# A change to a kernel

A Trainium2 kernel in Tile. Each change is traced through the code before it is run; then its result is given, and at the end why.

## The inputs

From the reference program:

~~~python
D_MODEL = 1024
BATCH = 1
SEQ = 2048
DEPTH = 1
DELTA_HEAD_DIM = 128
DELTA_WIDTH = D_MODEL // 2
N_DELTA_HEADS = DELTA_WIDTH // DELTA_HEAD_DIM
SHORT_CONV = 5
CHUNK = 64
POOL_WINDOWS = (2, 4, 8, 16)
N_POOL_GROUPS = len(POOL_WINDOWS)
POOL_WIDTH = D_MODEL - DELTA_WIDTH
POOL_GROUP_DIM = POOL_WIDTH // N_POOL_GROUPS
MIX_WIDTH = DELTA_WIDTH + POOL_WIDTH
IN_COLS = 4 * DELTA_WIDTH + 4 * N_DELTA_HEADS + POOL_WIDTH
N_EXPERTS = 16
EC_CAPACITY = 2
EXPERT_FF = 2 * D_MODEL
RMS_EPS = 1e-6
kernel_name = 'hybrid_deltanet_pool_ecmoe_encoder'
_drawn_inputs = setup_inputs
def setup_inputs(seed: int = 0) -> dict:
    key = jax.random.key(seed)
    ks = jax.random.split(key, 20)
    H = N_DELTA_HEADS
    nrm = lambda k, shape, fan_in: jax.random.normal(k, shape, jnp.float32) * (fan_in ** -0.5)
    gain = lambda k, shape: 1.0 + 0.02 * jax.random.normal(k, shape, jnp.float32)
    def dt_bias(k):
        dt = jnp.exp(jax.random.uniform(k, (DEPTH, H), jnp.float32, math.log(1e-3), math.log(1e-1)))
        return dt + jnp.log(-jnp.expm1(-dt))
    return {
        'x': jax.random.normal(ks[0], (BATCH, SEQ, D_MODEL), jnp.float32),
        'norm_mix_w': gain(ks[1], (DEPTH, D_MODEL)),
        'w_in': nrm(ks[2], (DEPTH, D_MODEL, IN_COLS), D_MODEL),
        'conv_w': nrm(ks[3], (DEPTH, SHORT_CONV, 3 * DELTA_WIDTH), SHORT_CONV),
        'a_log_fwd': jnp.log(jax.random.uniform(ks[4], (DEPTH, H), jnp.float32, 1.0, 16.0)),
        'dt_bias_fwd': dt_bias(ks[5]),
        'a_log_bwd': jnp.log(jax.random.uniform(ks[6], (DEPTH, H), jnp.float32, 1.0, 16.0)),
        'dt_bias_bwd': dt_bias(ks[7]),
        'head_norm_w': gain(ks[8], (DEPTH, DELTA_HEAD_DIM)),
        'pool_w': nrm(ks[9], (DEPTH, N_POOL_GROUPS, POOL_GROUP_DIM, POOL_GROUP_DIM), POOL_GROUP_DIM),
        'pool_scale': gain(ks[10], (DEPTH, POOL_WIDTH)),
        'w_out': nrm(ks[11], (DEPTH, MIX_WIDTH, D_MODEL), MIX_WIDTH),
        'norm_ffn_w': gain(ks[12], (DEPTH, D_MODEL)),
        'router_w': nrm(ks[13], (DEPTH, D_MODEL, N_EXPERTS), D_MODEL),
        'expert_w_gate': nrm(ks[14], (DEPTH, N_EXPERTS, D_MODEL, EXPERT_FF), D_MODEL),
        'expert_w_up': nrm(ks[15], (DEPTH, N_EXPERTS, D_MODEL, EXPERT_FF), D_MODEL),
        'expert_w_down': nrm(ks[16], (DEPTH, N_EXPERTS, EXPERT_FF, D_MODEL), EXPERT_FF),
        'norm_final_w': gain(ks[17], (D_MODEL,)),
    }
def setup_inputs(seed=0):
    import zlib
    import numpy as np
    out = dict(_drawn_inputs(seed))
    spreads = {}
    factors = {'norm_mix_w': 3.033,
     'a_log_fwd': 3.184,
     'head_norm_w': 5.873,
     'pool_scale': 4.106,
     'norm_ffn_w': 4.433,
     'norm_final_w': 2.876}
    for name, (base, spread) in spreads.items():
        noise = np.random.default_rng([zlib.crc32(name.encode()), seed]).standard_normal(out[name].shape)
        drawn = base * np.exp(spread * noise) if base else spread * noise
        out[name] = __import__('jax').numpy.asarray(drawn.astype(out[name].dtype))
    for name, factor in factors.items():
        out[name] = (out[name] * factor).astype(out[name].dtype)
    return out
~~~

## The kernel

This version passes the check below. Parts that the changes do not touch are left out, as marked.

~~~python
from contextlib import ExitStack
import concourse.bass as bass
import concourse.tile as tile
from concourse import mybir
F32 = mybir.dt.float32
F32R = mybir.dt.float32r
BF = mybir.dt.bfloat16
I32 = mybir.dt.int32
AF = mybir.ActivationFunctionType
OP = mybir.AluOpType
AX = mybir.AxisListType
P = 128
T, D = 2048, 1024
H, DH = 4, 128
NT = T // P
KD = D // P
NE, CAP, FF = 16, 256, 2048
EPS = 1e-6
WINDOWS = (2, 4, 8, 16)
PAD = 8
SPLIT = 7
def split3(nc, ps, lhs, rhs, first, last):
    (lh, ll), (rh, rl) = lhs, rhs
    nc.tensor.matmul(ps, lh, rh, start=first, stop=False)
    nc.tensor.matmul(ps, lh, rl, start=False, stop=False)
    nc.tensor.matmul(ps, ll, rh, start=False, stop=last)
class Kernel:
    def __init__(self, nc, tc, ins, out):
        self.nc, self.tc, self.out = nc, tc, out
        self.i = ins
    def dram(self, pool, name, shape, dt=F32):
        t = pool.tile(shape, dt, name=name)
        return t
    def constants(self, c):
        nc = self.nc
        jp = c.tile([P, P], F32, name="jp")
        nc.gpsimd.iota(jp, pattern=[[1, P]], base=0, channel_multiplier=-1,
                       allow_small_or_imprecise_dtypes=True)
        self.ident = c.tile([P, P], F32, name="ident")
        nc.vector.tensor_scalar(self.ident, jp, 0.0, None, op0=OP.is_equal)
        self.upto, self.after = [], []
        for d, (ge, lt) in enumerate(((OP.is_ge, OP.is_lt), (OP.is_le, OP.is_gt))):
            u = c.tile([P, P], F32, name=f"upto{d}")
            nc.vector.tensor_scalar(u, jp, 0.0, None, op0=ge)
            a = c.tile([P, P], F32R, name=f"after{d}")
            nc.vector.tensor_scalar(a, jp, 0.0, None, op0=lt)
            self.upto.append(u)
            self.after.append(a)
        self.ones = c.tile([P, P], F32, name="ones")
        nc.vector.memset(self.ones, 1.0)
        self.bmask = c.tile([P, 4, 32], F32, name="bmask")
        nc.vector.memset(self.bmask, 0.0)
        for b in range(4):
            nc.vector.memset(self.bmask[32 * b:32 * b + 32, b], 1.0)
        self.mhalf = c.tile([P, 64], F32, name="mhalf")
        nc.vector.memset(self.mhalf, -0.5)
        self.half = c.tile([P, 64], F32, name="half")
        nc.vector.memset(self.half, 0.5)
    def rsqrt(self, out, ss, scale, eps, shape_like=None):
        nc = self.nc
        n = out.shape[-1]
        nc.gpsimd.tensor_scalar(out, ss, scale, eps, op0=OP.mult, op1=OP.add)
        nc.gpsimd.tensor_tensor(out, out, self.mhalf[:, :n], op=OP.pow)
    def phase1(self, ctx, keep, dr):
        nc, tc, i = self.nc, self.tc, self.i
        E = ctx.enter_context
        xt = E(tc.tile_pool(name="xt", bufs=2))
        wp = E(tc.tile_pool(name="wp", bufs=2))
        cv = E(tc.tile_pool(name="cv", bufs=1))
        ns = E(tc.tile_pool(name="ns", bufs=1))
        mm = E(tc.tile_pool(name="mm", bufs=2, space=bass.MemoryType.PSUM))
        tr = E(tc.tile_pool(name="tr", bufs=2, space=bass.MemoryType.PSUM))
        kk = E(tc.tile_pool(name="kk", bufs=4, space=bass.MemoryType.PSUM))
        xs_ctx = ExitStack()
        xs = xs_ctx.enter_context(tc.tile_pool(name="xs", bufs=2))
        x2 = i["x"][0]
        w_in = i["w_in"][0]
        nw = xs.tile([P, D], F32, name="nw", bufs=1)
        nc.sync.dma_start(nw, bass.AP(tensor=i["norm_mix_w"].tensor, offset=i["norm_mix_w"].offset,
                                      ap=[[0, P], [1, D]]))
        cw = keep.tile([P, 12, 5], F32, name="cw")
        nc.scalar.dma_start(cw, i["conv_w"])
        nc.vector.tensor_scalar(cw, cw, 0.5, None, op0=OP.mult)
        dtb = keep.tile([P, 2, H], F32, name="dtb")
        alog = keep.tile([P, 2, H], F32, name="alog")
# ... lines 86 to 89 left out
        ea = keep.tile([P, 2, H], F32, name="ea")
        nc.scalar.activation(ea, alog, AF.Exp)
        nc.vector.tensor_scalar(ea, ea, -1.0, None, op0=OP.mult)
        sm = self.sm = {}
        for nm in ("g", "bt"):
            sm[nm] = keep.tile([P, NT, 2, H], F32, name="s_" + nm)
        for nm in ("ssk", "ssq", "rk2", "nk", "rq"):
            sm[nm] = keep.tile([P, NT, H], F32, name="s_" + nm)
        for nm in ("neg", "eg", "b2ek", "el"):
            sm[nm] = keep.tile([P, 2, NT, H], F32, name="s_" + nm)
        sm["gh"] = keep.tile([P, NT, 2, H], F32R, name="s_gh")
        sm["gl"] = keep.tile([P, NT, 2, H], F32, name="s_gl")
        sm["b2"] = keep.tile([P, NT, 2, H], F32, name="s_b2")
        xh, xl = {}, {}
        xin = {}
        def x_load(blk):
            xb = xin[blk] = self.big.tile([P, 4, D], F32, name="xin", tag="big", bufs=2)
            for t in range(4):
                tok = blk * 4 + t
                xr = xb[:, t]
                nc.sync.dma_start(xr, x2[tok * P:tok * P + P, :])
                sq = xs.tile([P, D], BF, name="sq", bufs=1)
                ss = xs.tile([P, 1], F32, name="ss")
                nc.scalar.activation(sq, xr, AF.Square, accum_out=ss)
                rs = xs.tile([P, 1], F32, name="rs")
                self.rsqrt(rs, ss, 1.0 / D, EPS)
                nc.vector.scalar_tensor_tensor(xr, xr, rs, nw, op0=OP.mult, op1=OP.mult)
        def x_block(blk):
            xh[blk] = xt.tile([P, KD, 512], F32R, name="xh")
            xl[blk] = xt.tile([P, KD, 512], F32R, name="xl")
            for t in range(4):
                for q in range(2):
                    pt = tr.tile([P, 512], F32, name="tr")
                    for k in range(4):
                        nc.tensor.transpose(pt[:, k * P:k * P + P],
                                            xin[blk][:, t, (q * 4 + k) * P:(q * 4 + k + 1) * P], self.ident)
                    oh = xh[blk][:, q * 4:q * 4 + 4, t * P:t * P + P]
                    ol = xl[blk][:, q * 4:q * 4 + 4, t * P:t * P + P]
                    pv = pt.rearrange("p (k c) -> p k c", k=4)
                    nc.scalar.copy(oh, pv)
                    nc.vector.tensor_tensor(ol, pv, oh.bitcast(F32), op=OP.subtract)
        def w_chunk(col, n=P):
            raw = wp.tile([P, KD, P], F32, name="wr")
            nc.sync.dma_start(raw[:, :, :n], w_in[:, col:col + n].rearrange("(k p) c -> p k c", p=P))
            hi = wp.tile([P, KD, P], F32R, name="wh", bufs=3)
            lo = wp.tile([P, KD, P], F32R, name="wl", bufs=3)
            nc.scalar.copy(hi[:, :, :n], raw[:, :, :n])
            nc.gpsimd.tensor_tensor(lo[:, :, :n], raw[:, :, :n], hi[:, :, :n].bitcast(F32), op=OP.subtract)
            return hi, lo
        def project(w, blk, n=P):
            ps = mm.tile([P, 512], F32, name="mm")
            for k in range(KD):
                split3(nc, ps[:n], (w[0][:, k, :n], w[1][:, k, :n]), (xh[blk][:, k], xl[blk][:, k]),
                       k == 0, k == KD - 1)
            return ps
        def decays(half):
            raw = wp.tile([P, KD, P], F32, name="wr")
            nc.sync.dma_start(raw[:, :, :16], w_in[:, 2048:2064].rearrange("(k p) c -> p k c", p=P))
            w = wp.tile([P, KD, P], F32R, name="wh", bufs=3)
            nc.vector.tensor_copy(w[:, :, :16], raw[:, :, :16])
            nc.vector.tensor_tensor(w[:, :, 16:32], raw[:, :, :16], w[:, :, :16].bitcast(F32), op=OP.subtract)
            ab = ns.tile([P, 8, 16], F32, name="ab")
            pa = tr.tile([P, 8, 32], F32, name="tr")
            for bb in range(2):
                blk = half * 2 + bb
                ps = mm.tile([P, 512], F32, name="mm")
# ... lines 156 to 159 left out
                abT = ns.tile([32, 512], F32, name="abT", tag="gu", bufs=2)
# ... lines 161 to 167 left out
            a = ns.tile([P, 8, 2, H], F32, name="a_in")
            tmp = ns.tile([P, 8, 2, H], F32, name="a_tmp")
            e = ns.tile([P, 8, 2, H], F32, name="a_e")
            z = ns.tile([P, 8, 2, H], F32, name="a_z")
# ... lines 172 to 190 left out
            nc.vector.tensor_copy(sm["gh"][:, ts], g[:, ts])
            nc.vector.tensor_tensor(sm["gl"][:, ts], g[:, ts], sm["gh"][:, ts].bitcast(F32), op=OP.subtract)
            pg = kk.tile([P, 3, 2, 8, H], F32, name="kk")
            for d in range(2):
                for n, m in enumerate((self.upto[d], self.after[d].bitcast(F32), self.ones)):
                    nc.tensor.matmul(pg[:, n, d], m, g[:, ts, d], start=True, stop=True)
            nc.scalar.activation(sm["eg"][:, :, ts], pg[:, 0], AF.Exp)
            nc.scalar.activation(sm["b2ek"][:, :, ts], pg[:, 1], AF.Exp)
            nc.scalar.activation(sm["el"][:, :, ts], pg[:, 2], AF.Exp)
            nc.vector.tensor_scalar(sm["neg"][:, :, ts], sm["eg"][:, :, ts], -1.0, None, op0=OP.mult)
        tiles = [(0, SPLIT), (SPLIT, NT)]
        carry = cv.tile([P, 12, 130], F32, name="carry")
        def channel(ct, half):
            col = ct * P
            w = w_chunk(col)
            lo_, hi_ = tiles[half]
            n = (hi_ - lo_) * P
            pre = cv.tile([P, 1156], F32, name="pre", bufs=2)
            off = 2 if half == 0 else 130
            if half == 0:
                nc.gpsimd.memset(pre[:, 0:2], 0.0)
            else:
                nc.gpsimd.tensor_copy(pre[:, 0:130], carry[:, ct])
                nc.gpsimd.memset(pre[:, 1154:1156], 0.0)
            for bb in range(2):
                ps = project(w, half * 2 + bb)
                nc.scalar.copy(pre[:, off + bb * 512:off + bb * 512 + 512], ps)
            if half == 0:
                nc.gpsimd.tensor_copy(carry[:, ct], pre[:, 2 + SPLIT * P - 2:2 + 1024])
            acc = cv.tile([P, 1152], F32, name="acc")
            o = cv.tile([P, 1152], F32, name="cvo", bufs=2)
            hn = n // 2 // P * P
            for s, m in ((0, hn), (hn, n - hn)):
                nc.scalar.activation(acc[:, s:s + m], pre[:, s:s + m], AF.Copy, scale=cw[:, ct, 0:1])
                for tap in range(1, 5):
                    nc.vector.scalar_tensor_tensor(acc[:, s:s + m], pre[:, s + tap:s + tap + m],
                                                   cw[:, ct, tap:tap + 1], acc[:, s:s + m],
                                                   op0=OP.mult, op1=OP.add)
                nc.scalar.activation(o[:, s:s + m], acc[:, s:s + m], AF.Tanh)
                nc.vector.scalar_tensor_tensor(o[:, s:s + m], o[:, s:s + m], 1.0, acc[:, s:s + m],
                                               op0=OP.add, op1=OP.mult)
            kind, h = divmod(ct, 4)
            if kind < 2:
                dst = dr["qT"] if kind == 0 else dr["kT"]
                nc.sync.dma_start(
                    dst[lo_:hi_, :, h].rearrange("t p c -> p t c"),
                    o[:, :n].rearrange("p (t c) -> p t c", c=P))
            for t0 in range(lo_, hi_, 4):
                m = min(4, hi_ - t0)
                pt = tr.tile([P, 4, P], F32, name="tr")
                for t in range(m):
                    s = (t0 - lo_ + t) * P
                    nc.tensor.transpose(pt[:, t], o[:, s:s + P], self.ident)
                if kind == 2:
                    st = cv.tile([P, 4, P], F32, name="st", bufs=2)
                    nc.vector.tensor_tensor(st[:, :m], pt[:, :m],
                                            sm["nk"][:, t0:t0 + m, h:h + 1].to_broadcast([P, m, P]), op=OP.mult)
                    nc.sync.dma_start(dr["v"][t0:t0 + m, :, h].rearrange("t p c -> p t c"), st[:, :m])
                else:
                    if kind == 1:
                        st = cv.tile([P, 4, P], F32, name="st", bufs=2)
                        nc.vector.tensor_copy(st[:, :m], pt[:, :m])
                        nc.sync.dma_start(dr["k"][t0:t0 + m, :, h].rearrange("t p c -> p t c"), st[:, :m])
                    ssv = sm["ssk" if kind == 1 else "ssq"]
                    jk = cv.tile([P, P], BF, name="jk", bufs=2)
                    for t in range(m):
                        nc.scalar.activation(jk, pt[:, t], AF.Square, accum_out=ssv[:, t0 + t, h:h + 1])
        def gate_channel(ct, half):
            w = w_chunk(3 * 512 + ct * P)
            for bb in range(2):
                blk = half * 2 + bb
                ps = project(w, blk)
                th = cv.tile([P, 4, P], F32, name="th", bufs=2)
                tf = th.rearrange("p t c -> p (t c)")
                nc.scalar.activation(tf, ps, AF.Tanh, scale=0.5)
                nc.vector.scalar_tensor_tensor(tf, tf, 1.0, ps, op0=OP.add, op1=OP.mult)
                nc.vector.tensor_scalar(tf, tf, 0.5, None, op0=OP.mult)
                nc.sync.dma_start(dr["z"][blk * 4:blk * 4 + 4, :, ct].rearrange("t p c -> p t c"), th)
        def pool_channel(ct, half):
            w = w_chunk(4 * 512 + 16 + ct * P)
            for bb in range(2):
                blk = half * 2 + bb
                ps = project(w, blk)
                st = cv.tile([P, 4, P], F32, name="th", bufs=2)
                sf = st.rearrange("p t c -> p (t c)")
                nc.scalar.copy(sf, ps)
                nc.sync.dma_start(dr["u"][ct, :, blk * 512:blk * 512 + 512], sf)
        def key_norms(half):
            s = slice(*tiles[half])
            n = (tiles[half][1] - tiles[half][0]) * H
            f = lambda a: a[:, s].rearrange("p t h -> p (t h)")
            nc.vector.tensor_scalar(f(sm["ssk"]), f(sm["ssk"]), EPS, None, op0=OP.add)
            nc.gpsimd.tensor_tensor(f(sm["nk"]), f(sm["ssk"]), self.half[:, :n], op=OP.pow)
            nc.vector.reciprocal(f(sm["rk2"]), f(sm["ssk"]))
            for d in range(2):
                nc.vector.tensor_tensor(sm["b2"][:, s, d], sm["bt"][:, s, d], sm["rk2"][:, s], op=OP.mult)
                nc.vector.tensor_tensor(sm["b2ek"][:, d, s], sm["b2ek"][:, d, s], sm["b2"][:, s, d], op=OP.mult)
        nco = None
        def pair_tile(j):
            kt = ns.tile([P, H, P], F32, name="kt", bufs=2)
            qt = ns.tile([P, H, P], F32, name="qt", bufs=2)
            nc.sync.dma_start(kt, dr["kT"][j])
            nc.sync.dma_start(qt, dr["qT"][j])
            pk = kk.tile([P, H, P], F32, name="kk")
            pq = kk.tile([P, H, P], F32, name="kk")
            for h in range(H):
                nc.tensor.matmul(pk[:, h], kt[:, h], kt[:, h], start=True, stop=True)
            for h in range(H):
                nc.tensor.matmul(pq[:, h], kt[:, h], qt[:, h], start=True, stop=True)
            for d in range(2):
                pe = kk.tile([P, H, P], F32, name="kk")
                for n, gp in enumerate((sm["gh"].bitcast(F32), sm["gl"])):
                    gu = ns.tile([P, H, P], F32R, name="gu", bufs=2)
                    nc.gpsimd.tensor_tensor(gu, self.upto[d][:, None].to_broadcast([P, H, P]),
                                            gp[:, j, d][:, :, None].to_broadcast([P, H, P]), op=OP.mult)
                    nc.tensor.matmul(pe, self.after[d], gu, start=(n == 0), stop=(n == 1))
                ex = ns.tile([P, H, P], F32, name="ex", bufs=2)
                nc.scalar.activation(ex, pe, AF.Exp)
                nc.gpsimd.tensor_tensor(ex, ex, self.upto[d][:, None].to_broadcast([P, H, P]), op=OP.mult)
                nn = ns.tile([P, H, P], F32, name="nn", bufs=2)
                for h in range(H):
                    nc.vector.scalar_tensor_tensor(nn[:, h], pk[:, h], sm["b2"][:, j, d, h:h + 1], ex[:, h],
                                                   op0=OP.mult, op1=OP.mult)
                nc.sync.dma_start(dr["N"][d, j], nn)
                u = d * 64 + j * 4
                for b in range(4):
                    r = slice(32 * b, 32 * b + 32)
                    nc.scalar.copy(nco[r, :, u:u + 4].rearrange("p c h -> p h c"),
                                   nn[r, :, 32 * b:32 * b + 32])
                pp = ns.tile([P, H, P], F32, name="pp")
                nc.vector.tensor_tensor(pp, pq, ex, op=OP.mult)
                nc.sync.dma_start(dr["P"][d, j], pp)
        def invert_load():
            A = self.big.tile([P, 32, 4, 32], F32, name="invA", tag="big", bufs=2)
            self.A = A
            for c0 in range(0, 32, 4):
                pt = tr.tile([P, 4, 4, 32], F32, name="tr")
                for c in range(4):
                    nc.tensor.transpose(pt[:, c].rearrange("p b s -> p (b s)"), nco[:, c0 + c], self.ident)
                nc.scalar.mul(A[:64, c0:c0 + 4], pt[:64], -1.0)
                nc.vector.tensor_scalar(A[64:, :, :, c0:c0 + 4].rearrange("p s b c -> p c b s"), pt[64:],
                                        -1.0, None, op0=OP.mult)
        def invert_step(s):
            A = self.A
            n = 31 - s
            tmp = cv.tile([P, 1024], F32, name="itmp", tag="acc")
            tv = tmp[:, :n * 4 * s].rearrange("p (i b j) -> p i b j", b=4, j=s)
            nc.vector.tensor_tensor(tv, A[:, s + 1:, :, s:s + 1].to_broadcast([P, n, 4, s]),
                                    A[:, s:s + 1, :, :s].to_broadcast([P, n, 4, s]), op=OP.mult)
            nc.vector.tensor_tensor(A[:, s + 1:, :, :s], A[:, s + 1:, :, :s], tv, op=OP.add)
        def invert_store():
            A = self.A
            nc.vector.memset(bass.AP(tensor=A.tensor, offset=A.offset, ap=[A.ap[0], [129, 32], [32, 4]]), 1.0)
            y = self.big.tile([P, P, 32], F32, name="y", tag="big", bufs=2)
            for c0 in range(0, 32, 4):
                pt = tr.tile([P, 4, P], F32, name="tr")
                for c in range(4):
                    nc.tensor.transpose(pt[:, c], A[:, c0 + c].rearrange("p b k -> p (b k)"), self.ident)
                nc.scalar.copy(y[:, :, c0:c0 + 4].rearrange("p u c -> p c u"), pt)
            self.y = y
        def interleave(tasks, extra):
            done = 0
            for n, f in enumerate(tasks):
                f()
                while done < len(extra) * (n + 1) // len(tasks):
                    extra[done]()
                    done += 1
        C = lambda ct, half: (lambda: channel(ct, half))
        Z = lambda ct, half: (lambda: gate_channel(ct, half))
        U = lambda ct, half: (lambda: pool_channel(ct, half))
        J = lambda j: (lambda: pair_tile(j))
        r4 = range(4)
        x_load(0)
        x_block(0)
# ... lines 365 to 367 left out
        nco = self.big.tile([P, 32, P], F32, name="nco", tag="big", bufs=2)
# ... lines 369 to 371 left out
        key_norms(0)
        for h in r4:
            C(h, 0)()
            U(h, 0)()
        x_load(2)
        interleave([C(8 + h, 0) for h in r4], [J(j) for j in range(SPLIT)])
# ... lines 378 to 380 left out
        decays(1)
        for h in r4:
            C(4 + h, 1)()
        key_norms(1)
        for h in r4:
            C(h, 1)()
        xs_ctx.close()
        pairs = [J(j) for j in range(SPLIT, NT)]
        interleave([C(8 + h, 1) for h in r4], pairs)
        invert_load()
        for n in range(1, 31):
            invert_step(n)
        for h in r4:
            Z(h, 1)()
        for h in r4:
# ... lines 396 to 401 left out
    def phase2(self, ctx, keep, dr):
        nc, tc, i, sm = self.nc, self.tc, self.i, self.sm
        E = ctx.enter_context
        ld = E(tc.tile_pool(name="ld", bufs=2))
        iv = E(tc.tile_pool(name="iv", bufs=1))
        sp = E(tc.tile_pool(name="sp", bufs=1))
        wo = E(tc.tile_pool(name="wo", bufs=1))
        po = E(tc.tile_pool(name="po", bufs=1))
        pc = E(tc.tile_pool(name="pc", bufs=2, space=bass.MemoryType.PSUM))
        sc = E(tc.tile_pool(name="sc", bufs=3, space=bass.MemoryType.PSUM))
        pp = E(tc.tile_pool(name="pp", bufs=3, space=bass.MemoryType.PSUM))
        yt = self.big.tile([P, P, 32], F32, name="yt", tag="big", bufs=2)
# ... lines 414 to 416 left out
        for d in range(2):
            for lst, nm in ((t1z, "t1z"), (t2z, "t2z")):
                z = iv.tile([P, H, P], F32, name=f"{nm}{d}")
# ... lines 420 to 425 left out
        def load(d, j):
            nt = ld.tile([P, H, P], F32, name=f"nt{d}", bufs=1)
            nc.sync.dma_start(nt, dr["N"][d, j])
            t = {"n": nt}
            for nm in ("kT", "v", "k", "qT"):
                t[nm] = ld.tile([P, H, P], F32, name=nm + str(d), bufs=1)
                nc.sync.dma_start(t[nm], dr[nm][j])
            t["p"] = ld.tile([P, H, P], F32, name=f"pt{d}", bufs=1)
            nc.sync.dma_start(t["p"], dr["P"][d, j])
            loads[d] = t
        xinv = {}
        def inverse(d, j):
            u0 = d * 64 + j * 4
            nt = loads[d]["n"]
            x = iv.tile([P, H, P], F32, name=f"x{d}")
            w = iv.tile([P, H, P], F32, name=f"w{d}")
# ... lines 442 to 445 left out
            ps = pc.tile([P, H, P], F32, name="pc")
# ... lines 447 to 450 left out
            ps = pc.tile([P, H, P], F32, name="pc")
# ... lines 452 to 455 left out
            ps = pc.tile([P, H, P], F32, name="pc")
# ... lines 457 to 459 left out
            ps = pc.tile([P, H, P], F32, name="pc")
# ... lines 461 to 464 left out
            ps = pc.tile([P, H, P], F32, name="pc")
# ... lines 466 to 469 left out
        S = {}
        osum = {}
        def scan(d, j, first, last):
# ... lines 473 to 477 left out
            else:
                ps = sc.tile([P, H, P], F32, name="sc")
                for h in range(H):
                    nc.tensor.matmul(ps[:, h], kt[:, h], s[:, h], start=True, stop=True)
                r = sp.tile([P, H, P], F32, name=f"r{d}")
# ... lines 483 to 485 left out
            pw = sc.tile([P, H, P], F32, name="sc")
            for h in range(H):
                nc.tensor.matmul(pw[:, h], xinv[d][:, h], r[:, h], start=True, stop=True)
            if not last:
                wk = sp.tile([P, H, P], F32, name=f"wk{d}")
                nc.vector.tensor_tensor(wk, pw, sm["b2ek"][:, d, j][:, :, None].to_broadcast([P, H, P]), op=OP.mult)
                ps = sc.tile([P, H, P], F32, name="sc")
                for h in range(H):
                    nc.tensor.matmul(ps[:, h], km[:, h], wk[:, h], start=True, stop=True)
                sn = sp.tile([P, H, P], F32, name=f"S{d}", bufs=2)
# ... lines 496 to 502 left out
            wb = sp.tile([P, H, P], F32, name=f"wb{d}")
            nc.vector.tensor_tensor(wb, pw, sm["b2"][:, j, d][:, :, None].to_broadcast([P, H, P]), op=OP.mult)
            o = sp.tile([P, H, P], F32, name="o", bufs=3)
            if not first:
                ps = sc.tile([P, H, P], F32, name="sc")
# ... lines 508 to 511 left out
            ps = sc.tile([P, H, P], F32, name="sc")
# ... lines 513 to 521 left out
            else:
                op_ = sp.tile([P, H, P], F32, name="oprev")
# ... lines 524 to 526 left out
        pwt = wo.tile([P, 4, P], F32, name="pwt")
        nc.sync.dma_start(pwt, i["pool_w"][0].rearrange("g c d -> c g d"))
        psc = wo.tile([P, 4], F32, name="psc")
        nc.sync.dma_start(psc, i["pool_scale"])
        edge = wo.tile([P, 4, 2, PAD], F32, name="edge")
# ... lines 532 to 540 left out
        def pool_block(g, b):
            w = WINDOWS[g]
            lo = w // 2
            W = 512 + 2 * PAD
            u = po.tile([P, W], F32, name="pu", tag="mh")
# ... lines 546 to 552 left out
            while n < w:
                nx = po.tile([P, W], F32, name="psum", tag=("ml", "xt")[n.bit_length() & 1])
                nc.gpsimd.tensor_tensor(nx[:, :W - 2 * n + 1], cur[:, :W - 2 * n + 1], cur[:, n:W - n + 1], op=OP.add)
                cur, n = nx, 2 * n
            df = po.tile([P, 512], F32, name="pdf", tag="h")
# ... lines 558 to 564 left out
            ps = pp.tile([P, 512], F32, name="pp")
            nc.tensor.matmul(ps, pwt[:, g], df, start=True, stop=True)
            om = po.tile([P, 4, P], F32, name="pom", tag="zt")
            nc.scalar.mul(om.rearrange("p t c -> p (t c)"), ps, psc[:, g:g + 1])
            nc.sync.dma_start(dr["pm"][b * 4:b * 4 + 4, :, g].rearrange("t p c -> p t c"), om)
        oh = wo.tile([P, KD, D], F32R, name="oh")
        ol = wo.tile([P, KD, D], F32R, name="ol")
        def out_weights(k):
            raw = po.tile([P, D], F32, name="owr", tag="xr")
            nc.sync.dma_start(raw, i["w_out"][0, k * P:k * P + P, :])
            nc.scalar.copy(oh[:, k], raw)
            nc.vector.tensor_tensor(ol[:, k], raw, oh[:, k].bitcast(F32), op=OP.subtract)
        hw = wo.tile([P, 1], F32, name="hw")
        nc.sync.dma_start(hw, i["head_norm_w"])
        fw = wo.tile([P, D], F32, name="fw")
        nc.sync.dma_start(fw, bass.AP(tensor=i["norm_ffn_w"].tensor, offset=i["norm_ffn_w"].offset,
                                      ap=[[0, P], [1, D]]))
        rw = wo.tile([P, KD, NE], F32, name="rw")
        nc.sync.dma_start(rw, i["router_w"])
        probs = self.probs
        def finish(j):
            o = osum[j]
            ss = po.tile([P, H], F32, name="oss")
            sq = po.tile([P, P], BF, name="osq")
# ... lines 589 to 594 left out
            mh = po.tile([P, KD, P], F32R, name="mh")
            ml = po.tile([P, KD, P], F32R, name="ml")
            zt = po.tile([P, H, P], F32, name="zt")
            nc.sync.dma_start(zt, dr["z"][j])
            pt = pp.tile([P, H, P], F32, name="pp")
# ... lines 600 to 604 left out
            pm = po.tile([P, 4, P], F32, name="pm")
# ... lines 606 to 608 left out
            xr = po.tile([P, D], F32, name="xr")
            nc.sync.dma_start(xr, i["x"][0, j * P:j * P + P, :])
            h_ = po.tile([P, D], F32, name="h")
            for n in range(2):
                cs = slice(n * 512, n * 512 + 512)
                ps = pp.tile([P, 512], F32, name="pp")
# ... lines 615 to 618 left out
            s1 = po.tile([P, 1], F32, name="s1")
# ... lines 620 to 623 left out
            xt = po.tile([P, KD, P], F32, name="xt")
            for q in range(2):
                pt = pp.tile([P, 4, P], F32, name="pp")
# ... lines 627 to 629 left out
            ps = pp.tile([P, 512], F32, name="pp")
            for k in range(KD):
                nc.tensor.matmul(ps[:NE, :P], rw[:, k], xt[:, k], start=(k == 0), stop=(k == KD - 1))
            lg = po.tile([NE, P], F32, name="lg")
            nc.vector.tensor_copy(lg, ps[:NE, :P])
            ps = pp.tile([P, 512], F32, name="pp")
            nc.tensor.transpose(ps[:, :NE], lg, self.ident[:NE, :NE])
            mx = po.tile([P, 1], F32, name="mx")
            nc.vector.tensor_reduce(mx, ps[:, :NE], axis=AX.X, op=OP.max)
            nc.vector.tensor_scalar(mx, mx, -1.0, None, op0=OP.mult)
            ex = po.tile([P, NE], F32, name="pex")
            zs = po.tile([P, 1], F32, name="zs")
# ... lines 642 to 648 left out
        for st in range(NT):
# ... lines 650 to 663 left out
    def topk(self, ctx, keep):
        nc, tc = self.nc, self.tc
        E = ctx.enter_context
        tk = E(tc.tile_pool(name="tk", bufs=1))
        pt = E(tc.tile_pool(name="tkp", bufs=2, space=bass.MemoryType.PSUM))
        W = 256
        v = tk.tile([P, NE, 8], F32, name="v")
        nc.gpsimd.iota(v, pattern=[[8, NE], [0, 8]], base=0, channel_multiplier=-1,
                       allow_small_or_imprecise_dtypes=True)
        same = tk.tile([P, P], F32, name="same")
# ... lines 674 to 676 left out
        sameb = tk.tile([P, P], BF, name="sameb")
        nc.vector.tensor_copy(sameb, same)
        prevb = tk.tile([P, P], BF, name="prevb")
        nc.vector.tensor_tensor(prevb, same, self.after[1].bitcast(F32), op=OP.mult)
        ps = pt.tile([P, W], F32, name="tp")
        for a in range(2):
            nc.tensor.transpose(ps[:, a * P:a * P + P], self.probs[:, a].rearrange("p e s -> p (e s)"), self.ident)
        pr = tk.tile([P, W], F32, name="pr")
        nc.vector.tensor_copy(pr, ps)
        thr = tk.tile([P, 1], I32, name="thr", bufs=2)
        cand = tk.tile([P, 1], I32, name="cand", bufs=2)
        nc.vector.memset(thr, 0)
        nc.vector.memset(cand, 1 << 29)
        junk = tk.tile([P, W], BF, name="junk")
        for bit in range(29, -1, -1):
            cnt = tk.tile([P, 1], BF, name="cnt", bufs=2)
            nc.vector.tensor_scalar(junk, pr, cand.bitcast(F32), None, op0=OP.is_ge, op1=OP.add, accum_out=cnt)
            tot = pt.tile([P, 1], F32, name="tot")
            nc.tensor.matmul(tot, sameb, cnt, start=True, stop=True)
            m = tk.tile([P, 1], I32, name="m", bufs=2)
            nc.vector.tensor_scalar(m, tot, CAP - 0.5, float(1 << bit), op0=OP.is_ge, op1=OP.mult)
            nthr = tk.tile([P, 1], I32, name="thr", bufs=2)
            if bit:
                cand = tk.tile([P, 1], I32, name="cand", bufs=2)
# ... lines 701 to 704 left out
        gt = tk.tile([P, W], BF, name="gt")
        c2 = tk.tile([P, 2], BF, name="c2")
        nc.vector.tensor_scalar(gt, pr, tf, None, op0=OP.is_gt, op1=OP.add, accum_out=c2[:, 0:1])
        eq = tk.tile([P, W], BF, name="eq")
        nc.vector.tensor_scalar(eq, pr, tf, None, op0=OP.is_equal, op1=OP.add, accum_out=c2[:, 1:2])
        tot = pt.tile([P, 2], F32, name="tot")
        nc.tensor.matmul(tot[:, 0:1], sameb, c2[:, 0:1], start=True, stop=True)
        nc.tensor.matmul(tot[:, 1:2], prevb, c2[:, 1:2], start=True, stop=True)
        room = tk.tile([P, 2], F32, name="room")
# ... lines 714 to 716 left out
        sc = tk.tile([P, W], F32, name="sc")
        nc.vector.tensor_tensor_scan(sc, eq, eq, 0.0, op0=OP.add, op1=OP.max)
        sel = tk.tile([P, W], F32, name="sel")
        nc.vector.scalar_tensor_tensor(sel, sc, room[:, 0:1], eq, op0=OP.is_le, op1=OP.mult)
        c1 = tk.tile([P, 1], BF, name="c1")
        nc.vector.scalar_tensor_tensor(sel, sel, 0.0, gt, op0=OP.add, op1=OP.add, accum_out=c1)
        tot = pt.tile([P, 1], F32, name="tot")
        nc.tensor.matmul(tot, prevb, c1, start=True, stop=True)
        off = tk.tile([P, 1], F32, name="off")
# ... lines 726 to 729 left out
        ps = pt.tile([P, W], F32, name="tp")
        for a in range(2):
            nc.tensor.transpose(ps[:, a * P:a * P + P], sc[:, a * P:a * P + P], self.ident)
        self.slot = keep.tile([P, 2, NE, 8], F32, name="slot")
        nc.vector.tensor_copy(self.slot.rearrange("p a e s -> p (a e s)"), ps)
        self.what = keep.tile([P, 2, NE, 8, 5], BF, name="what")
        wt = self.what
        ii = tk.tile([P, 2, NE, 8], F32, name="ii")
# ... lines 738 to 743 left out
        rem = tk.tile([P, 2, NE, 8], F32, name="rem")
# ... lines 745 to 749 left out
        it = tk.tile([P, CAP], F32, name="it")
        nc.gpsimd.iota(it, pattern=[[1, CAP]], base=0, channel_multiplier=0, allow_small_or_imprecise_dtypes=True)
        self.iota = keep.tile([P, CAP], BF, name="iota")
        nc.vector.tensor_copy(self.iota, it)
    def experts(self, ctx, dr):
        nc, tc, i = self.nc, self.tc, self.i
        E = ctx.enter_context
        raw = E(tc.tile_pool(name="raw", bufs=5))
        hl = E(tc.tile_pool(name="hl", bufs=2))
        xp = E(tc.tile_pool(name="xp", bufs=2))
        hp = E(tc.tile_pool(name="hp", bufs=2))
        yp = E(tc.tile_pool(name="yp", bufs=1))
        psg = E(tc.tile_pool(name="psg", bufs=2, space=bass.MemoryType.PSUM))
        psy = E(tc.tile_pool(name="psy", bufs=1, space=bass.MemoryType.PSUM))
        pst = E(tc.tile_pool(name="pst", bufs=1, space=bass.MemoryType.PSUM))
        wg, wu, wd = (i["expert_w_" + n][0] for n in ("gate", "up", "down"))
        FC = 256
        NF = FF // FC
        def tokens(e):
            ps = pst.tile([5, CAP], F32, name="pl", tag="pl")
            for n in range(NT):
                seg, a = divmod(n, 2)
                oh = xp.tile([P, CAP], BF, name="oh", bufs=8)
                nc.vector.tensor_scalar(oh, self.iota, self.slot[:, a, e, seg:seg + 1], None, op0=OP.is_equal)
                nc.tensor.matmul(ps, self.what[:, a, e, seg], oh, start=(n == 0), stop=(n == NT - 1))
            row = xp.tile([5, CAP], F32, name="lrow", bufs=1)
            nc.vector.tensor_copy(row, ps)
            ps = pst.tile([P, 2, 5], F32, name="pl2", tag="pl")
            for t in range(2):
                nc.tensor.transpose(ps[:, t], row[:, t * P:t * P + P], self.ident[:5, :5])
            c = xp.tile([P, 2, 5], F32, name="lc")
            nc.vector.tensor_copy(c, ps)
            idx = xp.tile([P, 2], I32, name="idx")
            nc.vector.scalar_tensor_tensor(idx, c[:, :, 0], float(P), c[:, :, 1], op0=OP.mult, op1=OP.add)
            gate = xp.tile([P, 2], F32, name="gate")
# ... lines 785 to 787 left out
        def gather(idx):
            xh = xp.tile([P, KD, CAP], F32R, name="xh")
            xl = xp.tile([P, KD, CAP], F32R, name="xl")
            xg = []
            for t in range(2):
                g = xp.tile([P, D], F32, name="xg")
# ... lines 794 to 796 left out
            for kp in range(KD // 2):
                pt = pst.tile([P, 2, CAP], F32, name="pt")
# ... lines 799 to 806 left out
        def weights(e, fc):
            W = {}
            for nm, w in (("g", wg), ("u", wu), ("d", wd)):
# ... lines 810 to 814 left out
                r = raw.tile(sh, F32, name="r" + nm, tag="r")
                nc.sync.dma_start(r, src)
                hi = hl.tile(sh, F32R, name="h" + nm)
                lo = hl.tile(sh, F32R, name="l" + nm)
# ... lines 819 to 822 left out
        def gate_up(W, f, x):
            pg = psg.tile([P, 2, CAP], F32, name="pg")
# ... lines 825 to 830 left out
            s = hp.tile([P, CAP], F32, name="s")
# ... lines 832 to 834 left out
            hh = hp.tile([P, CAP], F32R, name="hh")
            hl_ = hp.tile([P, CAP], F32R, name="hlo")
# ... lines 837 to 839 left out
        def down(W, f, h, ys, first, last):
            hi, lo = W["d"]
            for t in range(2):
                ts = slice(t * P, t * P + P)
                for a, b, st, sp_ in ((h[0], hi, first, False), (h[0], lo, False, False), (h[1], hi, False, last)):
                    for n in range(2):
                        nc.tensor.matmul(ys[t * 2 + n], a[:, ts], b[:, f, n * 512:n * 512 + 512],
                                         start=st, stop=sp_)
        def scatter(ys, idx, gate):
            for t in range(2):
                yo = yp.tile([P, D], F32, name=f"yo{t}")
                for n in range(2):
                    nc.vector.tensor_scalar(yo[:, n * 512:n * 512 + 512], ys[t * 2 + n], gate[:, t:t + 1], None,
                                            op0=OP.mult)
                nc.gpsimd.indirect_dma_start(out=dr["h"], out_offset=bass.IndirectOffsetOnAxis(ap=idx[:, t:t + 1], axis=0),
                                             in_=yo, in_offset=None, compute_op=OP.add)
        out2 = self.out[0]
        tail = {}
        def norm(o, h, sq):
            ss = xp.tile([P, 1], F32, name="fss")
            nc.scalar.activation(sq, h, AF.Square, accum_out=ss)
            self.rsqrt(ss, ss, 1.0 / D, EPS)
            nc.vector.scalar_tensor_tensor(o, h, ss, tail["w"], op0=OP.mult, op1=OP.mult)
        def tail_load(idx):
            w = xp.tile([P, D], F32, name="fnw", tag="xl")
            nc.sync.dma_start(w, bass.AP(tensor=i["norm_final_w"].tensor, offset=i["norm_final_w"].offset,
                                         ap=[[0, P], [1, D]]))
            tail["w"] = w
            hg = xp.tile([P, 2, D], F32, name="hg", tag="xh")
            for t in range(2):
                nc.gpsimd.indirect_dma_start(out=hg[:, t], out_offset=None, in_=dr["h"],
                                             in_offset=bass.IndirectOffsetOnAxis(ap=idx[:, t:t + 1], axis=0))
            tail["h"] = hg
        def tail_rows(j):
            h = xp.tile([P, D], F32, name="fh", tag="xg")
            nc.sync.dma_start(h, dr["h"][j * P:j * P + P, :])
            o = yp.tile([P, D], F32, name="fo", tag=f"yo{j % 2}")
            norm(o, h, o)
            nc.sync.dma_start(out2[j * P:j * P + P, :], o)
        def tail_last(ys, idx, gate):
            for t in range(2):
                h = tail["h"][:, t]
                for n in range(2):
                    cs = slice(n * 512, n * 512 + 512)
                    nc.vector.scalar_tensor_tensor(h[:, cs], ys[t * 2 + n], gate[:, t:t + 1], h[:, cs],
                                                   op0=OP.mult, op1=OP.add)
                o = yp.tile([P, D], F32, name="fo", tag=f"yo{t}")
                norm(o, h, o)
                nc.gpsimd.indirect_dma_start(out=out2, out_offset=bass.IndirectOffsetOnAxis(ap=idx[:, t:t + 1], axis=0),
                                             in_=o, in_offset=None)
# ... lines 890 to 892 left out
        for e in range(NE):
            (idx, gate), x = nxt, xnext
            ys = [psy.tile([P, 512], F32, name=f"y{n}") for n in range(4)]
            for fc in range(NF):
                W = weights(e, fc)
# ... lines 898 to 902 left out
                    def behind(e=e, W=W, f=f, h=h, ys=ys, ft=ft, idx=idx, gate=gate):
                        down(W, f, h, ys, ft == 0, ft == FF // P - 1)
                        if ft == FF // P - 1:
                            (scatter if e < NE - 1 else tail_last)(ys, idx, gate)
# ... lines 907 to 917 left out
    def build(self):
        tc = self.tc
        with ExitStack() as ctx:
            E = ctx.enter_context
            keep = E(tc.tile_pool(name="keep", bufs=1))
            dp = E(tc.tile_pool(name="scratch", bufs=1, space=bass.MemoryType.DRAM))
            hs = [NT, P, H, P]
            dr = {n: dp.tile(hs, F32, name="d_" + n) for n in ("qT", "kT", "k", "v", "z", "o", "pm")}
            dr.update({n: dp.tile([2] + hs, F32, name="d_" + n) for n in ("N", "P")})
            dr["u"] = dp.tile([4, P, T], F32, name="d_u")
            dr.update({n: dp.tile([T, D], F32, name="d_" + n) for n in ("h", "xn")})
            self.probs = keep.tile([P, 2, NE, 8], F32, name="probs")
            self.constants(keep)
            with ExitStack() as c:
                self.big = c.enter_context(tc.tile_pool(name="big", bufs=1))
                mix = c.enter_context(tc.tile_pool(name="mix", bufs=1))
                with ExitStack() as c2:
                    self.phase1(c2, mix, dr)
                with ExitStack() as c2:
                    self.phase2(c2, mix, dr)
            keep2 = E(tc.tile_pool(name="keep2", bufs=1))
            with ExitStack() as c:
                self.topk(c, keep2)
            with ExitStack() as c:
                self.experts(c, dr)
_INS = ["x", "norm_mix_w", "w_in", "conv_w", "a_log_fwd", "dt_bias_fwd", "a_log_bwd", "dt_bias_bwd",
        "head_norm_w", "pool_w", "pool_scale", "w_out", "norm_ffn_w", "router_w",
        "expert_w_gate", "expert_w_up", "expert_w_down", "norm_final_w"]
_LAID = {
# ... lines 947 to 951 left out
_OUTS = [((1, T, D), "float32")]
def kernel(**inputs):
# ... lines 954 to 960 left out
    for name in _INS:
# ... lines 962 to 964 left out
        args[name] = nc.dram_tensor(f"in_{name}_dram", a.shape, _mybir.dt.from_np(a.dtype), kind="ExternalInput").ap()
    shape, dtype = _OUTS[0]
    out = nc.dram_tensor("out_0_dram", shape, _mybir.dt.from_np(_np.dtype(dtype)), kind="ExternalOutput").ap()
# ... lines 968 to 972 left out
~~~

## The check

Each version is built for the chip and then run in the instruction-level simulator with its race detector on. The run must end, and the outputs must be finite and agree with the reference within bounds. A version can fail by a data race, a semaphore race, a deadlock, NaN or inf, wrong values, a read of memory that it has not written, or a refusal by the build. The simulator fills memory that was never written with NaN and refuses most reads of bytes that still belong to an earlier tile. Tile gives a tile its slot at its first write; tiles of one tag take their slots in the order in which the code first writes them, while other ready work may be reordered; a deadlock over slots is found when the kernel is built. The race detector takes semaphore waits and drains, with what follows from them, as order. Queue order serves between TensorE's matmuls and transposes, except in the row-tile case below; on another engine it does not order a compute instruction's write after an earlier compute instruction's read, whatever the distance. It also counts as data races, when nothing orders them, two engines on one PSUM bank and 32-partition quadrant, reads included; two matmuls from different row tiles of one tiling mode into one bank and quadrant; and two Pool instructions in which different Q7 cores both read or both write the same 16 partitions, the cores being counted from each operand's start partition. A wait on an engine's compute instruction covers its earlier compute instructions. Most reads of SBUF or PSUM bytes last written under another tensor's name are refused, padding included.

## Change 1, to the kernel above

~~~diff
--- before.py
+++ after.py
@@ -33,7 +33,8 @@
         return t
     def constants(self, c):
         nc = self.nc
-        jp = c.tile([P, P], F32, name="jp")
+        tmp = ExitStack()
+        jp = tmp.enter_context(self.tc.tile_pool(name="jp", bufs=1)).tile([P, P], F32, name="jp")
         nc.gpsimd.iota(jp, pattern=[[1, P]], base=0, channel_multiplier=-1,
                        allow_small_or_imprecise_dtypes=True)
         self.ident = c.tile([P, P], F32, name="ident")
@@ -56,6 +57,7 @@
         nc.vector.memset(self.mhalf, -0.5)
         self.half = c.tile([P, 64], F32, name="half")
         nc.vector.memset(self.half, 0.5)
+        tmp.close()
     def rsqrt(self, out, ss, scale, eps, shape_like=None):
         nc = self.nc
         n = out.shape[-1]
@@ -70,7 +72,7 @@
         ns = E(tc.tile_pool(name="ns", bufs=1))
         mm = E(tc.tile_pool(name="mm", bufs=2, space=bass.MemoryType.PSUM))
         tr = E(tc.tile_pool(name="tr", bufs=2, space=bass.MemoryType.PSUM))
-        kk = E(tc.tile_pool(name="kk", bufs=4, space=bass.MemoryType.PSUM))
+        kk = E(tc.tile_pool(name="kk", bufs=3, space=bass.MemoryType.PSUM))
         xs_ctx = ExitStack()
         xs = xs_ctx.enter_context(tc.tile_pool(name="xs", bufs=2))
         x2 = i["x"][0]
@@ -199,7 +201,6 @@
             nc.scalar.activation(sm["el"][:, :, ts], pg[:, 2], AF.Exp)
             nc.vector.tensor_scalar(sm["neg"][:, :, ts], sm["eg"][:, :, ts], -1.0, None, op0=OP.mult)
         tiles = [(0, SPLIT), (SPLIT, NT)]
-        carry = cv.tile([P, 12, 130], F32, name="carry")
         def channel(ct, half):
             col = ct * P
             w = w_chunk(col)
@@ -210,13 +211,13 @@
             if half == 0:
                 nc.gpsimd.memset(pre[:, 0:2], 0.0)
             else:
-                nc.gpsimd.tensor_copy(pre[:, 0:130], carry[:, ct])
+                nc.sync.dma_start(pre[:, 0:130], dr["carry"][ct])
                 nc.gpsimd.memset(pre[:, 1154:1156], 0.0)
             for bb in range(2):
                 ps = project(w, half * 2 + bb)
                 nc.scalar.copy(pre[:, off + bb * 512:off + bb * 512 + 512], ps)
             if half == 0:
-                nc.gpsimd.tensor_copy(carry[:, ct], pre[:, 2 + SPLIT * P - 2:2 + 1024])
+                nc.sync.dma_start(dr["carry"][ct], pre[:, SPLIT * P:2 + 1024])
             acc = cv.tile([P, 1152], F32, name="acc")
             o = cv.tile([P, 1152], F32, name="cvo", bufs=2)
             hn = n // 2 // P * P
@@ -242,13 +243,13 @@
                     s = (t0 - lo_ + t) * P
                     nc.tensor.transpose(pt[:, t], o[:, s:s + P], self.ident)
                 if kind == 2:
-                    st = cv.tile([P, 4, P], F32, name="st", bufs=2)
+                    st = cv.tile([P, 4, P], F32, name="st", bufs=3)
                     nc.vector.tensor_tensor(st[:, :m], pt[:, :m],
                                             sm["nk"][:, t0:t0 + m, h:h + 1].to_broadcast([P, m, P]), op=OP.mult)
                     nc.sync.dma_start(dr["v"][t0:t0 + m, :, h].rearrange("t p c -> p t c"), st[:, :m])
                 else:
                     if kind == 1:
-                        st = cv.tile([P, 4, P], F32, name="st", bufs=2)
+                        st = cv.tile([P, 4, P], F32, name="st", bufs=3)
                         nc.vector.tensor_copy(st[:, :m], pt[:, :m])
                         nc.sync.dma_start(dr["k"][t0:t0 + m, :, h].rearrange("t p c -> p t c"), st[:, :m])
                     ssv = sm["ssk" if kind == 1 else "ssq"]
@@ -260,7 +261,7 @@
             for bb in range(2):
                 blk = half * 2 + bb
                 ps = project(w, blk)
-                th = cv.tile([P, 4, P], F32, name="th", bufs=2)
+                th = cv.tile([P, 4, P], F32, name="th", tag="st", bufs=3)
                 tf = th.rearrange("p t c -> p (t c)")
                 nc.scalar.activation(tf, ps, AF.Tanh, scale=0.5)
                 nc.vector.scalar_tensor_tensor(tf, tf, 1.0, ps, op0=OP.add, op1=OP.mult)
@@ -271,7 +272,7 @@
             for bb in range(2):
                 blk = half * 2 + bb
                 ps = project(w, blk)
-                st = cv.tile([P, 4, P], F32, name="th", bufs=2)
+                st = cv.tile([P, 4, P], F32, name="th", tag="st", bufs=3)
                 sf = st.rearrange("p t c -> p (t c)")
                 nc.scalar.copy(sf, ps)
                 nc.sync.dma_start(dr["u"][ct, :, blk * 512:blk * 512 + 512], sf)
@@ -298,15 +299,7 @@
             for h in range(H):
                 nc.tensor.matmul(pq[:, h], kt[:, h], qt[:, h], start=True, stop=True)
             for d in range(2):
-                pe = kk.tile([P, H, P], F32, name="kk")
-                for n, gp in enumerate((sm["gh"].bitcast(F32), sm["gl"])):
-                    gu = ns.tile([P, H, P], F32R, name="gu", bufs=2)
-                    nc.gpsimd.tensor_tensor(gu, self.upto[d][:, None].to_broadcast([P, H, P]),
-                                            gp[:, j, d][:, :, None].to_broadcast([P, H, P]), op=OP.mult)
-                    nc.tensor.matmul(pe, self.after[d], gu, start=(n == 0), stop=(n == 1))
-                ex = ns.tile([P, H, P], F32, name="ex", bufs=2)
-                nc.scalar.activation(ex, pe, AF.Exp)
-                nc.gpsimd.tensor_tensor(ex, ex, self.upto[d][:, None].to_broadcast([P, H, P]), op=OP.mult)
+                ex = decay[j, d]
                 nn = ns.tile([P, H, P], F32, name="nn", bufs=2)
                 for h in range(H):
                     nc.vector.scalar_tensor_tensor(nn[:, h], pk[:, h], sm["b2"][:, j, d, h:h + 1], ex[:, h],
@@ -317,9 +310,21 @@
                     r = slice(32 * b, 32 * b + 32)
                     nc.scalar.copy(nco[r, :, u:u + 4].rearrange("p c h -> p h c"),
                                    nn[r, :, 32 * b:32 * b + 32])
-                pp = ns.tile([P, H, P], F32, name="pp")
+                pp = ns.tile([P, H, P], F32, name="pp", bufs=2)
                 nc.vector.tensor_tensor(pp, pq, ex, op=OP.mult)
                 nc.sync.dma_start(dr["P"][d, j], pp)
+        decay = {}
+        def decay_tile(j):
+            for d in range(2):
+                pe = kk.tile([P, H, P], F32, name="pe", tag="pe", bufs=1)
+                for n, gp in enumerate((sm["gh"].bitcast(F32), sm["gl"])):
+                    gu = ns.tile([P, H, P], F32R, name="gu", bufs=2)
+                    nc.gpsimd.tensor_tensor(gu, self.upto[d][:, None].to_broadcast([P, H, P]),
+                                            gp[:, j, d][:, :, None].to_broadcast([P, H, P]), op=OP.mult)
+                    nc.tensor.matmul(pe, self.after[d], gu, start=(n == 0), stop=(n == 1))
+                ex = decay[j, d] = ns.tile([P, H, P], F32, name="ex", bufs=6)
+                nc.scalar.activation(ex, pe, AF.Exp)
+                nc.gpsimd.tensor_tensor(ex, ex, self.upto[d][:, None].to_broadcast([P, H, P]), op=OP.mult)
         def invert_load():
             A = self.big.tile([P, 32, 4, 32], F32, name="invA", tag="big", bufs=2)
             self.A = A
@@ -358,7 +363,12 @@
         C = lambda ct, half: (lambda: channel(ct, half))
         Z = lambda ct, half: (lambda: gate_channel(ct, half))
         U = lambda ct, half: (lambda: pool_channel(ct, half))
-        J = lambda j: (lambda: pair_tile(j))
+        def J(j, to):
+            def f():
+                if j + 2 < to:
+                    decay_tile(j + 2)
+                pair_tile(j)
+            return f
         r4 = range(4)
         x_load(0)
         x_block(0)
@@ -373,8 +383,10 @@
         for h in r4:
             C(h, 0)()
             U(h, 0)()
+        decay_tile(0)
+        decay_tile(1)
         x_load(2)
-        interleave([C(8 + h, 0) for h in r4], [J(j) for j in range(SPLIT)])
+        interleave([C(8 + h, 0) for h in r4], [J(j, SPLIT) for j in range(SPLIT)])
         x_block(2)
         x_load(3)
         x_block(3)
@@ -384,8 +396,10 @@
         key_norms(1)
         for h in r4:
             C(h, 1)()
+        decay_tile(SPLIT)
+        decay_tile(SPLIT + 1)
         xs_ctx.close()
-        pairs = [J(j) for j in range(SPLIT, NT)]
+        pairs = [J(j, NT) for j in range(SPLIT, NT)]
         interleave([C(8 + h, 1) for h in r4], pairs)
         invert_load()
         for n in range(1, 31):
@@ -924,6 +938,7 @@
             hs = [NT, P, H, P]
             dr = {n: dp.tile(hs, F32, name="d_" + n) for n in ("qT", "kT", "k", "v", "z", "o", "pm")}
             dr.update({n: dp.tile([2] + hs, F32, name="d_" + n) for n in ("N", "P")})
+            dr["carry"] = dp.tile([12, P, 130], F32, name="d_carry")
             dr["u"] = dp.tile([4, P, T], F32, name="d_u")
             dr.update({n: dp.tile([T, D], F32, name="d_" + n) for n in ("h", "xn")})
             self.probs = keep.tile([P, 2, NE, 8], F32, name="probs")
~~~

### Trace

1. The hunks, in order.
 - `constants`: `jp` moves from `keep` to a pool of its own, closed by `tmp.close()`.
 - `kk` goes from 4 to 3 PSUM bufs.
 - The SBUF tile `carry` is removed. `channel` stores to `dr["carry"][ct]` and reloads from it with sync DMAs.
 - `st` goes from 2 to 3 bufs, and the two `th` tiles join tag `st`.
 - In `pair_tile`, the block that makes `ex` becomes `ex = decay[j, d]`, and `pp` gets 2 bufs.
 - New `decay_tile(j)`: PSUM tag `pe` with 1 buf, `gu` with 2, `ex` with 6.
 - `J(j, to)` runs `decay_tile(j + 2)` before `pair_tile(j)`. Calls for tiles 0, 1, 7 and 8 are added ahead of the loops.
 - `build` adds `d_carry`, shape [12, P, 130].

2. Pool for `jp`. The iota writes it on GpSimd. Five vector operations read it: one for `ident` and two for each of the two directions. All precede `tmp.close()`, and no later printed line names `jp`. Could a later tile write those bytes early? The tile's release depends on all of its accessors, so a new owner waits for the last compare. Could a later tile read old `jp` bytes? Only by reading bytes it did not write; the new accesses are checked for that below. `ExitStack` is imported at the top. Tiles of `keep` are made while the inner pool is open, as `cw` in `mix` is made while `xs` is open.

3. PSUM count. `mm` 2 + `tr` 2 + `kk` 3 + `pe` 1 = 8 banks, and the Trainium skill's PSUM page gives 8 banks of 2 KiB per partition. `pe` is H*P = 512 fp32, exactly one bank. `pg` in `decays` is 3*2*8*4 = 192 fp32 and fits a `kk` slot. The total is unchanged and nothing shares a bank.

4. Slots of `kk`. Pair 0 takes slots 0 and 1 for `pk` and `pq`. Pair 1 takes slot 2 and then slot 0, which waits for the four vector reads of `pk` in each direction of pair 0. Those reads need `ex` of tile 0, made earlier. `pg` of `decays(1)` follows all pairs of the first half. Each wait points to earlier code.

5. Slots of `ex`, run by hand. `decay_tile(0)` and `decay_tile(1)` take 4 slots. J(0) makes tile 2, for 6 slots, then pair 0 reads (0,0) and (0,1). J(1) makes tile 3, whose two slots are those of tile 0. Their readers, `nn` and `pp` of pair 0, stand earlier in the code. At J(4), tile 6 takes the slots of tile 3, read in J(3). J(5) tests 7 < 7 and makes nothing, as does J(6). All of the first half is then read. Tiles 7 and 8 take four released slots, J(7) makes tile 9, J(13) makes tile 15, and J(14) and J(15) make none. Every key `decay[j, d]` for 0..15 exists before its pair.

6. The single `pe` slot. Direction 1 waits for the exp of direction 0, which writes `ex`. Could that exp wait on something behind `pe`? It waits only on an `ex` slot whose pair precedes it in code, and pairs use `kk`, never `pe`. No cycle. Two matmuls, `start=(n == 0)` and `stop=(n == 1)`, form the group alone in the bank, so its flag clear hits no other group.

7. Are the inputs of `decay_tile` written? It reads `gh` and `gl` at tile j. `decays(half)` writes `[:, ts]`; the line defining `ts` is left out, but two blocks of four tiles per half give tiles 0..7 and 8..15. `pg` in that function reads the same eight. `decay_tile(7)` needs only half 0; `decay_tile(8)` follows the printed `decays(1)`. The first half stops at tile 6. The call of `decays(0)` is in left-out lines before `key_norms(0)`, and `key_norms(0)` already consumes its `bt`. The moved block no longer sits behind `pk`, and it needs nothing from it: `b2` is used only in `pair_tile`.

8. The carry range. Old start: 2 + 7*128 - 2 = 896. New start: `SPLIT * P` = 896. End 1026 in both, width 130. `pre` in half 0 is written at 0:2 and 2:1026, so the source is fully written. The destination `dr["carry"][ct]` is [128, 130] fp32. The reload writes `pre[:, 0:130]`, the copies 130:1154, the memset 1154:1156. The taps of half 1 read up to 4 + 1152 = 1156, all covered.

9. Order of the carry. The skill's DMA page warns that two DMAs on one queue are not ordered, so the reload must wait for the store's semaphore. `dr["carry"]` is a Tile tile, so the read-after-write dependency is tracked through its access history, and Tile emits the wait. The store also reads `pre`; the slot's release includes the store as an accessor. The reload's target is likewise tracked against the activation and tap reads. Calls for ct 4..7 in half 0 lie in left-out lines; the removed `carry` relied on the same producer.

10. Tag `st`. All users are [P, 4, P] fp32 with bufs=3. Each is written, perhaps modified, and stored; no function holds one while waiting for another. In `channel`, `st[:, :m]` for m = 3 (tiles 4..6) or 1 (tile 15) is written and read over the same range, so no stale bytes are read.

11. GpSimd operands. `gu` and the mask multiply use SBUF only; exp reads PSUM on ScalarE. All start at partition 0, so each core keeps its own 16 partitions. The legality is unchanged by the move.

12. SBUF growth: `carry` -6240, `th` -4096, `st` +2048, `ex` +8192, `pp` +2048, `jp` -512, net +1440 bytes. Is there room? Phase 1 in bytes: `keep` 5120; `big` 32768; `mix` 6240 with `cw` padded to 256; `xt` 65536; `wp` 8192 + 12288 + 12288 = 32768; `cv` 9248 + 4608 + 9216 + 6144 + 512 = 29728; `ns` 512 + 4096 + 1024 + 8192 + 12288 + 4096 + 4096 = 34304; `xs` 4096 + 2048 + 128 = 6272. Sum 212736.

13. The SBUF page gives 224 - 16, about 208 KiB, or 212992 bytes. 256 bytes remain, provided left-out lines make no tile. The printed excerpt shows isolated `tile` lines between the gaps, so a hidden tile is not indicated. With `jp` still in `keep` the sum would be 213248, over the limit; closing its pool before phase 1 brings it under. The space fits on the printed lines, with a thin margin.

14. Weighing. No race, slot cycle, unwritten read or value change was found: `ex` holds the same formula under the right key. The riskiest new access is the reload `nc.sync.dma_start(pre[:, 0:130], dr["carry"][ct])`, closed by `dr["carry"]` being a tracked `dp.tile`. The remaining doubt is a refusal for space, within 256 bytes. The forecast is that the version passes.

Verdict before the run: it passes the check (chance of passing: 83 in 100).

### Result

The version passed the check.

## Why change 1 passed

A near version was refused by the build:

~~~text
ValueError: Not enough space for pool "xs" with 6.125 kb per partition, max_allocated=0 in MemoryType.SB. There was 5.6875 kb per partition left
  Pool allocated at kernel.py:75
  line 982, in kernel: Kernel(nc, tc, args, out).build()
  line 932, in build: with ExitStack() as ctx:
~~~

From that version to this one:

~~~diff
--- before.py
+++ after.py
@@ -34,5 +34,6 @@
     def constants(self, c):
         nc = self.nc
-        jp = c.tile([P, P], F32, name="jp")
+        tmp = ExitStack()
+        jp = tmp.enter_context(self.tc.tile_pool(name="jp", bufs=1)).tile([P, P], F32, name="jp")
         nc.gpsimd.iota(jp, pattern=[[1, P]], base=0, channel_multiplier=-1,
                        allow_small_or_imprecise_dtypes=True)
@@ -57,4 +58,5 @@
         self.half = c.tile([P, 64], F32, name="half")
         nc.vector.memset(self.half, 0.5)
+        tmp.close()
     def rsqrt(self, out, ss, scale, eps, shape_like=None):
         nc = self.nc
~~~

The place nearest to breaking is SBUF space in phase 1. Six `ex` slots and a second `pp` add 10240 bytes per partition, and the third `st` adds 2048. Removing `carry` (6240) and the two-slot tag `th` (4096) returns 10336, so the growth without `jp` is 1952 bytes.

The near version keeps `jp` in `keep`, where its 512 bytes stay held. Its message says that `xs` needs 6.125 kb and 5.6875 kb is left: 448 bytes short. In the passing version `jp` has a pool of its own, and `tmp.close()` returns it before `phase1` opens its pools. That leaves 6.1875 kb, a margin of 64 bytes. The deciding rule, from the message, is that a pool must fit in what the open pools leave.

The early close is sound in the code: `jp` has one iota writer and five vector compares as readers, all above `tmp.close()`, and no later printed line uses it. Tile's release follows all accessors.

The other new risks close too. Every `ex` slot is reused only after its pair's readers. PSUM stays at 2 + 2 + 3 + 1 = 8 banks. The `carry` reload depends on a tracked DRAM tile.

On a chip. No chip run of this version is shown, and a pass in the simulator leaves that open.

The trace in hindsight. Step 13 decided it: with `jp` still in `keep` the sum goes over, and closing its pool brings it under.

Step 12 is false in "9248": `pre` is 4624 bytes, 4640 when padded to 32 as `cw` was, so 9280 for two, and "Sum 212736" becomes 212768.

Step 13 is false in "256 bytes remain": the message gives 5.6875 + 0.5 - 6.125 kb, or 64 bytes. Its 213248, 256 over the limit, is also off: the near version was 448 bytes short. Against 212992 the corrected sum would leave 224, 160 more than the message gives, so 212992 is too high as an exact limit, which is about 212,800.

The result settles the space doubt. Steps 7 and 9 rested partly on left-out calls and `ts`. Step 7 is also too wide in "`b2` is used only in `pair_tile`": `key_norms` writes and reads it and `scan` reads it, but `decay_tile` does not, so its conclusion stands.

To carry over. When a change adds buffers near the SBUF limit, add up the pools open together in padded bytes, and check that any tile moved to a pool closed early has its last reader before the close.
